# A change to a kernel

A Trainium2 kernel in raw Bass. Each change is traced through the code before it is run; then its result is given, and at the end why.

## The inputs

From the reference program:

~~~python
D_MODEL = 1024
BATCH = 1
SEQ = 256
DEPTH = 1
HEAD_DIM = 64
ROPE_DIM = HEAD_DIM // 4
ROPE_THETA = 500000.0
DIFF_HEADS = 4
DIFF_V_DIM = 2 * HEAD_DIM
NSA_HEADS = 8
NSA_KV_HEADS = 2
NSA_GROUP = NSA_HEADS // NSA_KV_HEADS
N_BRANCH = 3
CMP_BLOCK = 32
CMP_STRIDE = 16
CMP_HIDDEN = 4 * HEAD_DIM
SEL_BLOCK = 64
SEL_TOP_N = 16
WINDOW = 512
D_FF = 2816
Q_BLOCK = 128
SEL_Q_CHUNK = 64
MIX_WIDTH = DIFF_HEADS * DIFF_V_DIM + NSA_HEADS * HEAD_DIM
IN_SIZES = (DIFF_HEADS * 2 * HEAD_DIM, DIFF_HEADS * 2 * HEAD_DIM, DIFF_HEADS * DIFF_V_DIM,
            NSA_HEADS * HEAD_DIM) + (NSA_KV_HEADS * HEAD_DIM,) * 6 + (NSA_HEADS * N_BRANCH,)
IN_WIDTH = sum(IN_SIZES)
EPS = 1e-6
NEG_INF = -1e30
FORCE_SCORE = 1e9
DEPTH_2 = 2
ATTN_HEADS = 16
ATTN_KV_HEADS = 4
ATTN_GROUP = ATTN_HEADS // ATTN_KV_HEADS
ATTN_HEAD_DIM = 64
ATTN_Q_DIM = ATTN_HEADS * ATTN_HEAD_DIM
ATTN_KV_DIM = ATTN_KV_HEADS * ATTN_HEAD_DIM
ATTN_IN_DIM = ATTN_Q_DIM + 2 * ATTN_KV_DIM
WINDOW_2 = 128
def setup_inputs(seed=0):
    out = dict(first_inputs(seed))
    for name, value in second_inputs(seed + 1).items():
        if name != "x":
            out[name + "_2"] = value
    return out
def setup_inputs(seed=0):
    import zlib
    import numpy as np
    out = dict(_drawn_inputs(seed))
    spreads = {}
    factors = {'lambda_k1': 8.0,
     'lambda_q2': 8.0,
     'cmp_pe_k': 8.0,
     'attn_q_gain_2': 7.648,
     'attn_k_gain_2': 8.0,
     'gdn_norm_2': 3.486,
     'ffn_conv_b_2': 5.572,
     'attn_sinks_2': 8.0}
    for name, (base, spread) in spreads.items():
        noise = np.random.default_rng([zlib.crc32(name.encode()), seed]).standard_normal(out[name].shape)
        drawn = base * np.exp(spread * noise) if base else spread * noise
        out[name] = jnp.asarray(drawn.astype(out[name].dtype))
    for name, factor in factors.items():
        out[name] = (out[name] * factor).astype(out[name].dtype)
    return out
~~~

## The kernel

This version passes the check below. Parts that the changes do not touch are left out, as marked.

~~~python
from contextlib import ExitStack
import numpy as _np
import concourse.bass as bass
from concourse import mybir
SEQ, D = 256, 1024
ITEM = 2048
EPS = 1e-6
NEG = -1e30
MIX_Q_ORDER = [0, 4, 1, 5, 2, 6, 3, 7]
ATT_Q_ORDER = [8 * p + 4 * a + j for p in range(2) for j in range(4) for a in range(2)]
ATT_HEADS = [4 * g + h for g in range(4) for h in (0, 2, 1, 3)]
LEVELS = [1, 2, 4, 8, 16, 32, 64]
# ... lines 13 to 17 left out
COUNTS = [("ff1", 33), ("mix_in", 15), ("mix_out", 4), ("ff2", 33), ("att_in", 6), ("att_out", 4),
# ... lines 19 to 24 left out
TURNS = ["ff1", "mix_in", "mix_out", "ff2", "att_in", "att_out", "glu1", "gdn_qkv", "gdn_out0", "gdn_out1", "glu2"]
NORMS = ["ff1", "mix_in", "ff2", "att_in", "glu1", "gdn_qkv", "glu2"]
# ... lines 27 to 29 left out
def two_blocks(nc, ins, out):
# ... lines 31 to 33 left out
    with ctx:
        def sb(name, shape, dt=f32):
            return ctx.enter_context(nc.sbuf_tensor(name, shape, dt))
        def sem(name):
            return ctx.enter_context(nc.semaphore(name))
# ... lines 39 to 41 left out
        aT_hi = sb("aT_hi", [128, 8, SEQ], f32r)
        aT_lo = sb("aT_lo", [128, 8, SEQ], f32r)
        with nc.sbuf_tensor("z_silu", [128, 8, 512], f32) as z_silu:
            pass
        hT_hi = sb("hT_hi", [128, 8, SEQ], f32r)
        hT_lo = sb("hT_lo", [128, 8, SEQ], f32r)
# ... lines 48 to 56 left out
        def columns(buffer, table, name):
            at = 0
            for n, width in table.items():
                if n == name:
                    return buffer[:, at:at + width]
                at += width
# ... lines 63 to 75 left out
        bank = [ctx.enter_context(nc.psum_tensor(f"bank{i}", [128, 512], f32)) for i in range(8)]
        used = [0]
        def room(*shape):
            n = 1
            for s in shape:
                n *= s
            at = used[0]
            used[0] += n
            assert used[0] <= 15232, used[0]
            flat = arena[:, at:at + n]
            if len(shape) == 1:
                return flat
            names = "abcd"[:len(shape)]
            sizes = {c: s for c, s in zip(names[1:], shape[1:])}
            return flat.rearrange(f"p ({' '.join(names)}) -> p {' '.join(names)}", **sizes)
        used[0] = 0
        f_gate = room(2, SEQ)
        f_tanh = room(2, SEQ)
# ... lines 94 to 103 stand in the diff
        kc_diag = room(2, 16)
        v_cmp = room(128)
        v_diag = room(8, 64)
        cmp_s = room(2, 8, 16)
        mixed = room(1024)
        c_expT = room(2, 128)
        c_sums = expoT
        c_mask = room(2, 16)
        used[0] = 0
        qkv = room(2, 4096)
        qkT = room(16, SEQ)
        g_work = room(5, 512)
# ... lines 116 to 124 left out
        at = [0]
        def small(*shape):
# ... lines 127 to 129 left out
            at[0] += n
            assert at[0] <= 800, at[0]
            flat = stat[:, at[0] - n:at[0]]
# ... lines 133 to 165 left out
        post_gain_loaded, stored = sem("post_gain_loaded"), sem("stored")
        w_hi_done, w_lo_done, item_done = sem("w_hi_done"), sem("w_lo_done"), sem("item_done")
        dve_step, act_step, pool_step = sem("dve_step"), sem("act_step"), sem("pool_step")
        x_ready = sem("x_ready")
        squares_ready, variance_ready, rstd_ready = sem("squares_ready"), sem("variance_ready"), sem("rstd_ready")
        rows_ready, turned, turned_hi, turned_lo = sem("rows_ready"), sem("turned"), sem("turned_hi"), sem("turned_lo")
        gate_scaled, gate_conv, gate_tanh = sem("gate_scaled"), sem("gate_conv"), sem("gate_tanh")
        hid_ready, hid_hi, hid_lo = sem("hid_ready"), sem("hid_hi"), sem("hid_lo")
        y_done = sem("y_done")
# ... lines 175 to 180 stand in the diff
        gates_ready, gates_tanh = sem("gates_ready"), sem("gates_tanh")
        scores_ready, neg_max_ready, expo_ready = sem("scores_ready"), sem("neg_max_ready"), sem("expo_ready")
        expo_turned, expoT_ready, pv_done = sem("expo_turned"), sem("expoT_ready"), sem("pv_done")
        expo_normed = sem("expo_normed")
        sink_args, sink_expo = sem("sink_args"), sem("sink_expo")
        diff_squares, diff_normed, diff_turned = sem("diff_squares"), sem("diff_normed"), sem("diff_turned")
        c_twice, c_rows, c_rows_turned = sem("c_twice"), sem("c_rows"), sem("c_rows_turned")
        c_turned, c_copied, c_blocks = sem("c_turned"), sem("c_copied"), sem("c_blocks")
        c_gelu_arg, c_tanh, c_hidden = sem("c_gelu_arg"), sem("c_tanh"), sem("c_hidden")
# ... lines 190 to 204 left out
        r_state, r_state_copied, r_read, r_rhs = sem("r_state"), sem("r_state_copied"), sem("r_read"), sem("r_rhs")
        r_out, r_out_read = sem("r_out"), sem("r_out_read")
        z_tanh, z_used = sem("z_tanh"), sem("z_used")
        o_last = sem("o_last")
        o_squares, o_variance, o_rstd, o_normed = sem("o_squares"), sem("o_variance"), sem("o_rstd"), sem("o_normed")
        lam_args, lam_expo, trig_args, trig_done = sem("lam_args"), sem("lam_expo"), sem("trig_args"), sem("trig_done")
        HEADS = {"mix_in": [], "att_in": []}
        for n in range(8):
            HEADS["mix_in"].append((n % 4, 4 + n % 4, n // 4, 1792 + 128 * (n % 4), None, n % 4))
# ... lines 214 to 220 stand in the diff
        GROUPS = {n: [(0, 4 * g, 4) for g in range(len(h) // 4)] + [(1, 2 * g, 2) for g in range(len(h) // 2)]
                  for n, h in HEADS.items()}
        GROUPS["mix_in"][6:10] = [(1, 0, 2), (1, 4, 2), (1, 2, 2), (1, 6, 2)]
        UNITS = {name: [n for n, (t, h0, _) in enumerate(groups) if name == "att_in" or h0 >= 4]
                 for name, groups in GROUPS.items()}
        GROUPS_BEFORE = {"mix_in": 0, "att_in": len(GROUPS["mix_in"])}
        UNITS_BEFORE = {"mix_in": 0, "att_in": len(UNITS["mix_in"])}
        BANK_UNITS = {"mix_out": [None, None, 13, 15], "att_out": [len(UNITS["mix_in"]) + n for n in (6, 8, 10, 12)]}
# ... lines 229 to 234 stand in the diff
        def nsa_scale(k):
            return P("subln") if k < 4 else C("ones")[:, 0:1]
        def squares_of(p):
            return mixed[:, 512 * (p % 2):512 * (p % 2) + 512].rearrange("p (t c) -> p t c", t=2)
        turns_before = {name: n for n, name in enumerate(t for t in TURNS if t not in ("mix_out", "att_out"))}
        def turned_bank(name, j):
            return bank[4 + j] if name in NORMS or name == "gdn_out0" else bank[j]
        def heads_squared(t):
            return proj[:, t, 0:512]
# ... lines 244 to 287 left out
        def _(pe):
            def exact(to, w, left, start, stop, moving_w=False):
                w_parts, l_parts = w, left
                pairs = [(w_parts[0], l_parts[0]), (w_parts[0], l_parts[1]), (w_parts[1], l_parts[0])]
                for n, (a, b) in enumerate(pairs):
                    lhsT, rhs = (b, a) if moving_w else (a, b)
                    last = nc.tensor.matmul(to, lhsT, rhs, start=start and n == 0, stop=stop and n == 2)
# ... lines 295 to 297 left out
            def left(k, a=0, b=SEQ):
# ... lines 299 to 301 left out
            def turn_rows(name, source):
                def turn(t, k):
                    to = turned_bank(name, k // 2)[:, 256 * (k % 2) + 128 * t:256 * (k % 2) + 128 * t + 128]
                    return nc.tensor.transpose(to, source[:, t, 128 * k:128 * k + 128], ident)
# ... lines 306 to 321 left out
            def ffn(name):
                n_tiles, conv, f0 = FFNS[name]
                turn_rows(name, xn)
                def tile(f, i, q):
# ... lines 326 to 328 left out
                    to = bank[4 + f % 4]
                    for part in range(2):
                        for k in range(8):
                            at = 1024 * part + 128 * k
                            if f == 0 and part == 0 and k % 2 == 0:
                                pe.wait_ge(turned_lo, turn(name) + k // 2 + 1)
                            last = exact(to[:, 256 * part:256 * part + 256], weights(i, at, at + 128), left(k),
# ... lines 336 to 350 left out
            def first_use(i, kk, first):
                for name in ("mix_in", "att_in", "gdn_qkv"):
                    if i == FIRST[name] and first and kk % 2 == 0:
                        pe.wait_ge(turned_lo, turn(name) + kk // 2 + 1)
            def project_small(a, b):
                for kk in range(8):
                    last = exact(bank[7][0:b - a, 0:SEQ], (ws_hi[:, kk, a:b], ws_lo[:, kk, a:b]), left(kk),
# ... lines 358 to 383 left out
            def turn_heads(layer, b, to):
                before = HEAD_BANKS[layer][1]
                pe.wait_ge(heads_ready, before + b + 1)
                if b >= len(to):
                    pe.wait_ge(heads_copied, before + b + 1 - len(to))
                for j in range(2):
                    for t in range(2):
                        at = 128 * (2 * b + j)
                        last = nc.tensor.transpose(bank[to[b % len(to)]][:, 256 * j + 128 * t:256 * j + 128 * t + 128],
                                                   proj[:, t, at:at + 128], ident)
                last.then_inc(heads_turned, 1)
            def project_block(i, n, count_before):
                pe.wait_ge(w_lo_done, i + 1)
                if n >= 3:
                    pe.wait_ge(copied, count_before + n - 2)
# ... lines 399 to 405 left out
            def attention(layer):
                groups, base, units, u_base = GROUPS[layer], GROUPS_BEFORE[layer], UNITS[layer], UNITS_BEFORE[layer]
                def scores(n):
                    t, h0, count = groups[n]
                    width = 512 // count
                    to = score_bank[n % 3]
                    if n >= 3:
                        pe.wait_ge(expo_ready, base + n - 2)
                    mask = 0 if t == 0 else (2 if layer == "att_in" else 1)
# ... lines 415 to 423 stand in the diff
                    n = units[u]
                    pe.wait_ge(expo_normed, base + n + 1)
                    if u >= 1:
                        pe.wait_ge(expoT_ready, u_base + u)
                    for b in range(4):
                        last = nc.tensor.transpose(bank[6][:, 128 * b:128 * b + 128],
                                                   expo[:, n % 3, 128 * b:128 * b + 128], ident)
                    last.then_inc(expo_turned, 1)
                def values(u):
                    t, h0, count = groups[units[u]]
                    pe.wait_ge(expoT_ready, u_base + u + 1)
                    if layer == "mix_in" and h0 < 8:
                        for c in range(count):
                            _, _, _, v, _, head = HEADS[layer][h0 + c]
                            for kt in range(t + 1):
                                s = 128 * ((t + 1) * c + kt)
                                last = nc.tensor.matmul(bank[t][:, 128 * head:128 * head + 128],
                                                        expoT[:, u % 2, s:s + 128], proj[:, kt, v:v + 128],
# ... lines 442 to 458 stand in the diff
                u = 0
                for n in range(len(groups)):
                    if n == units[u]:
                        turn_expo(u)
                    if n + 3 < len(groups):
                        scores(n + 3)
                    if n == units[u]:
                        if u >= 1:
                            values(u - 1)
                        u += 1
                    if layer == "mix_in" and n == 14:
                        for t in range(2):
                            pe.wait_ge(diff_normed, t + 1)
                        for j in range(2):
                            for k in (2 * j, 2 * j + 1):
                                for t in range(2):
                                    at = 256 * (k % 2) + 128 * t
                                    last = nc.tensor.transpose(bank[j][:, at:at + 128],
# ... lines 477 to 479 left out
            def mixer_projection():
                for p, b in enumerate(MIX_ORDER):
                    i = FIRST["mix_in"] + p
# ... lines 483 to 494 left out
                    if p == 1:
                        project_small(0, 24)
                        pe.wait_ge(c_twice, 1)
                        for kv in range(2):
                            for g in range(2):
                                for t in range(2):
                                    at = 512 * t + 256 * kv + 128 * g
                                    last = nc.tensor.transpose(
                                        bank[kv][:, 256 * g + 128 * t:256 * g + 128 * t + 128],
                                        mixed[:, at:at + 128], ident)
# ... lines 505 to 509 left out
                    if p in TURN_AT:
                        turn_heads("mix_in", TURN_AT.index(p), [7])
                    if p == 9:
                        pe.wait_ge(c_rows, 2)
                        for kv in range(2):
                            for h in range(2):
                                at = 512 + 256 * kv + 128 * h
                                last = nc.tensor.transpose(bank[2][:, 64 * kv + 32 * h:64 * kv + 32 * h + 30],
                                                           mixed[0:30, at:at + 128], ident[0:30, 0:30])
                        last.then_inc(c_rows_turned, 1)
                    if p == 10:
                        compressed_products()
                    if p == 11:
                        pe.wait_ge(c_values, 1)
                        nc.tensor.matmul(bank[2][:, 0:128], C("spread")[0:15, :], v_cmp[0:15, :],
                                         start=True, stop=True).then_inc(c_spread, 1)
                    if p == 12:
                        pe.wait_ge(c_operands, 1)
                        pe.wait_ge(heads_copied, 6)
# ... lines 529 to 535 stand in the diff
                        for t in range(2):
                            pe.wait_ge(c_probs, t + 1)
                            last = nc.tensor.transpose(bank[2][:, 128 * t:128 * t + 128],
                                                       cmp_s[:, t].rearrange("p h c -> p (h c)"), ident)
                        last.then_inc(c_probs_turned, 1)
                pe.wait_ge(c_probsT, 1)
                for k in range(4):
                    for t in range(2):
                        nc.tensor.matmul(bank[2 + k // 2][:, 256 * (k % 2) + 128 * t:256 * (k % 2) + 128 * t + 128],
                                         v_diag.rearrange("p h c -> p (h c)")[:, 128 * k:128 * k + 128],
                                         c_expT[:, t, :], start=k % 2 == 0 and t == 0, stop=False)
                pe.wait_ge(heads_copied, 7)
                pe.wait_ge(copied, 11)
# ... lines 549 to 560 left out
            def attention_projection():
                for p in range(6):
                    project_block(FIRST["att_in"] + p, p, 11)
                    if p >= 2:
                        turn_heads("att_in", p - 2, [3, 7])
                turn_heads("att_in", 4, [3, 7])
                pe.wait_ge(heads_copied, 12)
                pe.wait_ge(copied, 17)
            def z_part(b, first, last_one):
                for c in range(first, last_one):
# ... lines 571 to 580 left out
            def convolved():
                def rows(j):
# ... lines 583 to 591 left out
                def back(j):
# ... lines 593 to 595 left out
                    for n in range(2):
                        for t in range(2):
                            at = 128 * (2 * j + n)
                            last = nc.tensor.transpose(
                                bank[3 + 4 * (j % 2)][:, 256 * n + 128 * t:256 * n + 128 * t + 128],
                                qkv[:, t, at:at + 128], ident)
                    last.then_inc(g_qk_turned, 1)
                for k in range(16):
# ... lines 604 to 606 left out
                    for n in range(2):
                        for kk in range(8):
                            at = 256 * kk + 128 * n
                            first_use(FIRST["gdn_qkv"] + k, kk, n == 0)
                            last = exact(bank[4 + k % 3][:, 256 * n:256 * n + 256],
                                         weights(FIRST["gdn_qkv"] + k, at, at + 128), left(kk), kk == 0, kk == 7)
# ... lines 613 to 624 left out
                    if k >= 2:
                        rows(k - 2)
# ... lines 627 to 630 left out
                rows(14)
                pe.wait_ge(g_qk_copied, 8)
                z_part(0, 0, 8)
                rows(15)
            def delta(b):
                tok = [slice(0, 128), slice(128, 256)]
                col = [slice(128 * c, 128 * c + 128) for c in range(4)]
# ... lines 638 to 642 left out
                for t in range(2):
                    rows, prods = bank[4 * t], bank[4 * t + 1]
                    for c in range(4):
                        g_row = decay[:, t, 4 * b + c:4 * b + c + 1].broadcast_to((128, 128))
                        nc.tensor.matmul(rows[:, col[c]], g_row, C("upto"), start=True, stop=True)
# ... lines 648 to 667 left out
                for n in range(1, len(LEVELS)):
                    for t in range(2):
                        at = 12 * b + 2 * (n - 1) + t
# ... lines 671 to 713 left out
                for to, first in ((4, 8), (5, 0)):
                    for c in range(2):
                        two = slice(256 * c, 256 * c + 256)
                        last = nc.tensor.matmul(bank[to][:, two], qkT[:, first + 2 * b + c, tok[1]], state[:, two],
# ... lines 718 to 734 left out
            turn_rows("mix_in", xn)
            pe.wait_ge(setup_done, 3)
            mixer_projection()
            attention("mix_in")
            project_out("mix_out")
            ffn("ff2")
            turn_rows("att_in", xn)
            attention_projection()
            attention("att_in")
# ... lines 744 to 756 left out
        def _(act):
            done = [0]
            def link(instruction):
                done[0] += 1
                instruction.then_inc(act_step, 1)
                act.wait_ge(act_step, done[0])
            def split(i, r=0):
# ... lines 764 to 768 left out
                nc.scalar.activation(w_hi[:, i % 3, :], raw[:, i % 3, :], ACT.Copy).then_inc(w_hi_done, 1)
            def turn_out(name, scale, banks=range(4)):
                hi = hT_hi if name == "gdn_out1" else aT_hi
                for j in banks:
                    source = turned_bank(name, j)
# ... lines 774 to 781 left out
                    for k in range(0, 2, step):
                        last = nc.scalar.activation(
                            hi[:, 2 * j + k:2 * j + k + step, :].rearrange("p a c -> p (a c)"),
                            source[:, 256 * k:256 * (k + step)], ACT.Copy, scale=scale(2 * j + k))
# ... lines 786 to 806 left out
            def ffn(name):
                n_tiles, conv, f0 = FFNS[name]
                pre_norm(name)
                def tile(f, i, q):
# ... lines 811 to 813 left out
                    if conv:
# ... lines 815 to 817 left out
                        nc.scalar.activation(f_gate[:, f % 2, :], gate, ACT.Identity,
                                             scale=at_tile(tap, f, q, 2), bias=at_tile(bias, f, q))\
# ... lines 820 to 822 left out
                    nc.scalar.activation(f_tanh[:, f % 2, :], tanh_of, ACT.Tanh, scale=0.5).then_inc(gate_tanh, 1)
                    split(i + 3, 2 * q)
                    act.wait_ge(hid_ready, f0 + f + 1 + 4 * q)
                    nc.scalar.activation(hT_hi[:, f % 4, :], f_hid[:, f % 2, :], ACT.Copy).then_inc(hid_hi, 1)
# ... lines 827 to 840 left out
                for y in range(4):
                    results_done(name, y // 2)
                    nc.scalar.activation(xn[:, y // 2, 512 * (y % 2):512 * (y % 2) + 512], bank[y][:, :], ACT.Square,
                                         accum_out=sumsq[:, y:y + 1]).then_inc(y_squares, 1)
            def copy_block(i, n, block):
                act.wait_ge(item_done, i + 1)
                nc.scalar.activation(proj[:, :, 256 * block:256 * block + 256],
                                     bank[4 + n % 3][:, :].rearrange("p (t c) -> p t c", t=2), ACT.Copy)\
                    .then_inc(copied, 1)
# ... lines 850 to 858 stand in the diff
                    if b < 11:
                        copy_block(i, projections(p), b)
                    split(i + 3)
                    if p == 1:
                        for kv in range(2):
                            act.wait_ge(c_turned, kv + 1)
                            rows = bank[kv][:, :].rearrange("p (g c) -> p g c", g=2)
                            nc.scalar.activation(blockT[0:64, kv, :, :], rows[0:64, :, :], ACT.Copy)
                            nc.scalar.activation(blockT[64:128, kv, :, 0:255], rows[64:128, :, 1:256], ACT.Copy)\
                                .then_inc(c_copied, 1)
                    if p == 2:
                        act.wait_ge(gates_ready, 1)
                        nc.scalar.activation(gates, bank[7][:, 0:64].rearrange("p (t c) -> p t c", t=2)[:, :, 0:24],
                                             ACT.Tanh, scale=0.5).then_inc(gates_tanh, 1)
                    if p in TURN_AT:
                        copy_heads("mix_in", TURN_AT.index(p), [7])
                    if p == 9:
                        act.wait_ge(c_gelu_arg, 1)
                        nc.scalar.activation(hidden2[:, :, 0:30], hidden2[:, :, 0:30], ACT.Tanh,
                                             scale=0.7978845608028654).then_inc(c_tanh, 1)
# ... lines 879 to 882 left out
            def attention_projection():
                for p in range(6):
                    i = FIRST["att_in"] + p
                    copy_block(i, p, p)
                    if p < 5:
                        act.wait_ge(copied, 11 + p + 1)
                        if p >= 2:
                            act.wait_ge(head_sums, p - 1)
                        nc.scalar.activation(squares_of(p), proj[:, :, 256 * p:256 * p + 256], ACT.Square)\
                            .then_inc(head_squares, 1)
                    split(i + 3)
                    if p >= 2:
                        copy_heads("att_in", p - 2, [3, 7])
                copy_heads("att_in", 4, [3, 7])
            def splits(first, n):
                for i in range(first, first + n):
# ... lines 899 to 902 left out
            def attention(layer):
                groups, base, units, u_base = GROUPS[layer], GROUPS_BEFORE[layer], UNITS[layer], UNITS_BEFORE[layer]
                def exponentials(n):
                    t, h0, count = groups[n]
                    width = 512 // count
# ... lines 908 to 910 left out
                    for c in range(count):
                        cols = slice(width * c, width * c + width)
                        last = nc.scalar.activation(expo[:, n % 3, cols], score_bank[n % 3][:, cols], ACT.Exp,
                                                    bias=neg_max[:, t, h0 + c:h0 + c + 1],
                                                    accum_out=total[:, t, h0 + c:h0 + c + 1])
                    last.then_inc(expo_ready, 1)
                    if layer == "att_in":
                        act.wait_ge(sink_args, n + 1)
                        sinks = coef[:, t, 16 + h0:16 + h0 + count]
# ... lines 920 to 922 left out
                for n in range(len(groups)):
                    if n in units:
# ... lines 925 to 928 left out
                        nc.scalar.activation(expoT[:, u % 2, :], bank[6][:, :], ACT.Copy)\
# ... lines 930 to 932 left out
                    if layer == "mix_in" and n in (3, 10):
                        diff_squared(n // 10)
                    if layer == "mix_in" and n == 15:
                        turn_out("mix_out", nsa_scale, range(2))
            def convolved():
                taps = P("gdn_conv").rearrange("p (f t) -> p f t", t=4)
                for k in range(16):
# ... lines 940 to 942 left out
                    for n in range(2):
                        last = nc.scalar.activation(g_conv[k % 3][:, 256 * n:256 * n + 256],
                                                    bank[4 + k % 3][:, 256 * n:256 * n + 256], ACT.Copy,
                                                    scale=taps[:, 2 * k + n, 3:4])
# ... lines 947 to 951 left out
                    nc.scalar.activation(g_tanh[k % 2], g_conv[k % 3], ACT.Tanh, scale=0.5).then_inc(g_tanh_ready, 1)
# ... lines 953 to 966 left out
            def rows_out(j):
                act.wait_ge(g_rows_turned, j + 1)
                nc.scalar.activation(qkv[:, :, 256 * j:256 * j + 256],
                                     bank[j % 3][:, :].rearrange("p (t c) -> p t c", t=2), ACT.Copy, scale=0.5)\
# ... lines 971 to 977 left out
            def heads_back(j):
                act.wait_ge(g_qk_turned, j + 1)
                nc.scalar.activation(qkT[:, 2 * j:2 * j + 2, :],
                                     bank[3 + 4 * (j % 2)][:, :].rearrange("p (j c) -> p j c", j=2), ACT.Copy)\
                    .then_inc(g_qk_copied, 1)
            def gates_exp():
                act.wait_ge(g_soft_args, 1)
                link(nc.scalar.activation(soft[:, :, 0:16], soft[:, :, 0:16], ACT.Exp))
                nc.scalar.activation(soft[:, :, 16:32], ba[:, :, 0:16], ACT.Tanh, scale=0.5)
                nc.scalar.activation(rate, P("a_log"), ACT.Exp)
                nc.scalar.activation(soft[:, :, 0:16], soft[:, :, 0:16], ACT.Ln, bias=1.0).then_inc(g_soft_done, 1)
            def split_half(i, h):
                act.wait_ge(slot_loaded[i % 3], 16 * (i // 3 + 1))
                act.wait_ge(item_done, i - 2)
                at = slice(1024 * h, 1024 * h + 1024)
                last = nc.scalar.activation(w_hi[:, i % 3, at], raw[:, i % 3, at], ACT.Copy)
                if h:
                    last.then_inc(w_hi_done, 1)
            def z_gate(i):
                act.wait_ge(item_done, FIRST["gdn_z"] + i + 1)
                nc.scalar.activation(z_silu[:, i, :], bank[3 + 4 * (i % 2)][:, :], ACT.Tanh, scale=0.5)\
# ... lines 999 to 1003 left out
            def delta(b):
                for t in range(2):
                    act.wait_ge(d_diff, 2 * b + t + 1)
                    nc.scalar.activation(level[t][0], level[t][0], ACT.Exp, scale=-1.0).then_inc(d_exp, 1)
                if b:
                    z_gate(2 * b - 1)
                for t in range(2):
                    act.wait_ge(d_mats_turned, 2 * b + t + 1)
                    nc.scalar.activation(low_T[t], bank[4 * t + 2][:, :], ACT.Copy)
                    nc.scalar.activation(qk_T[t], bank[4 * t][:, :], ACT.Copy).then_inc(d_mats_T, 1)
                for t in range(2):
                    act.wait_ge(d_first_turned, 2 * b + t + 1)
                    nc.scalar.activation(inv[t], bank[4 * t][:, :], ACT.Copy).then_inc(d_first_T, 1)
                for n in range(1, len(LEVELS)):
                    for t in range(2):
                        act.wait_ge(d_prod, 12 * b + 2 * (n - 1) + t + 1)
                        nc.scalar.activation(prod[t], bank[4 * t][:, :], ACT.Copy).then_inc(d_prod_copied, 1)
# ... lines 1021 to 1029 left out
                for t in range(2):
                    act.wait_ge(r_new, 2 * b + t + 1)
                    nc.scalar.activation(level[0][t], bank[2 + 4 * t][:, :], ACT.Copy).then_inc(r_new_copied, 1)
                    if t == 0:
                        act.wait_ge(r_state, b + 1)
                        nc.scalar.activation(level[1][0], bank[0][:, :], ACT.Copy).then_inc(r_state_copied, 1)
            def set_up():
                act.wait_ge(par_loaded, 32)
                nc.scalar.activation(ws_hi[:, :, :], P("small").rearrange("p (k c) -> p k c", c=56), ACT.Copy)\
# ... lines 1039 to 1043 left out
                nc.scalar.activation(trig[:, 2, :], trig[:, 0, :], ACT.Sin, scale=0.5).then_inc(trig_done, 1)
# ... lines 1045 to 1047 left out
            pre_norm("mix_in")
            mixer_projection()
            attention("mix_in")
# ... lines 1051 to 1055 left out
            pre_norm("att_in")
            attention_projection()
            attention("att_in")
# ... lines 1059 to 1068 left out
            turn_out("gdn_out0", lambda k: P("gdn_norm"))
            turn_out("gdn_out1", lambda k: P("gdn_norm"))
            split(FIRST["gdn_z"] + 10)
            splits(FIRST["gdn_out"], 7)
            ffn("glu2")
        @block.gpsimd
        def _(pool):
            steps = [0]
            def link(instruction):
# ... lines 1078 to 1083 stand in the diff
                    .then_inc(rstd_ready, 1)
            def load_post_gain(n):
                if n:
                    pool.wait_ge(x_ready, 2 * n)
                pool.dma_start(post_gain[:, :], ins["post_gains"][n:n + 1, :].broadcast_to((128, D)))\
                    .then_inc(post_gain_loaded, 16)
            link(nc.gpsimd.memset(half, -0.5))
            load_post_gain(0)
            powers = [0]
            def power_of(value, result):
                power(powers[0], value, result)
                powers[0] += 1
            def pre_norm():
                for t in range(2):
                    power_of(rstd[:, t:t + 1], rstd[:, t:t + 1])
            def post_norm():
                pre_norm()
            def norm_heads():
                for p in range(5):
                    pool.wait_ge(head_sums, p + 1)
                    r = head_rstd[:, 8 * p:8 * p + 8]
                    link(nc.gpsimd.tensor_tensor(r, r, half[:, 0:1].broadcast_to(r.shape), ALU.pow))
                    v = proj[:, :, 256 * p:256 * p + 256].rearrange("p t (h d) -> p t h d", d=64)
# ... lines 1107 to 1113 left out
            def gate_heads(b):
                root_heads(b)
                pool.wait_ge(o_rstd, b + 1)
                v = qkv[:, :, 2048 + 512 * b:2560 + 512 * b].rearrange("p t (h d) -> p t h d", h=4)
                link(nc.gpsimd.tensor_tensor(v, v, spread(r16[:, :, 4 * b:4 * b + 4], 128, 3), ALU.mult))
                pool.wait_ge(z_used, 2 * b + 2)
                for n in range(2):
                    o = qkv[:, :, 2048 + 512 * b + 256 * n:2304 + 512 * b + 256 * n]
                    last = nc.gpsimd.tensor_tensor(o, o, z_silu[:, 2 * b + n, :].rearrange("p (t c) -> p t c", t=2),
# ... lines 1123 to 1131 stand in the diff
            pre_norm()
            load_post_gain(2)
# ... lines 1134 to 1139 stand in the diff
                pool.wait_ge(g_variance, j + 1)
                r = qk_rstd[:, 4 * j:4 * j + 4]
                link(nc.gpsimd.tensor_tensor(r, r, half[:, 0:1].broadcast_to(r.shape), ALU.pow))
                v = qkv[:, :, 256 * j:256 * j + 256].rearrange("p t (h d) -> p t h d", h=2)
                nc.gpsimd.tensor_tensor(v, v, spread(r.rearrange("p (t h) -> p t h", t=2), 128, 3), ALU.mult)\
                    .then_inc(g_normed, 1)
            for b in range(4):
                for t in range(2):
                    pool.wait_ge(d_exp, 2 * b + t + 1)
# ... lines 1149 to 1174 left out
        def _(dve):
            chain = [0]
            def link(instruction):
                chain[0] += 1
                instruction.then_inc(dve_step, 1)
                dve.wait_ge(dve_step, chain[0])
# ... lines 1181 to 1187 left out
            def power_of(instruction):
                powers[0] += 1
                instruction.then_inc(variance_ready, 1)
                dve.wait_ge(rstd_ready, powers[0])
            def turn_out(name, scale, banks=range(4)):
                n = TURNS.index(name)
                hi, lo = (hT_hi, hT_lo) if name == "gdn_out1" else (aT_hi, aT_lo)
                for j in banks:
                    source = turned_bank(name, j)
                    dve.wait_ge(turned_hi, 4 * n + j + 1)
                    step = 1 if name in NORMS else 2
                    for k in range(0, 2, step):
                        tiles = slice(2 * j + k, 2 * j + k + step)
                        last = nc.vector.scalar_tensor_tensor(
                            lo[:, tiles, :].rearrange("p a c -> p (a c)"), source[:, 256 * k:256 * (k + step)],
                            scale(2 * j + k), hi[:, tiles, :].rearrange("p a c -> p (a c)").bitcast(f32),
# ... lines 1204 to 1221 left out
            def post_norm(layer, n, factor):
# ... lines 1223 to 1232 left out
                for t in range(2):
                    dve.wait_ge(rstd_ready, root)
                    for h in range(2):
                        c = slice(512 * h, 512 * h + 512)
# ... lines 1237 to 1286 left out
            def rope(b, cos, sin):
                v = proj[:, :, 256 * b:256 * b + 256].rearrange("p t (h d) -> p t h d", d=64)
                x1, x2 = v[:, :, :, 0:8], v[:, :, :, 8:16]
                at = 64 * (b % 3)
                parts = [rot[:, a, at:at + 64].rearrange("p (t h d) -> p t h d", t=2, d=8) for a in range(4)]
                cos, sin = spread(cos, 4, 2), spread(sin, 4, 2)
                for to, a, c in zip(parts, (x1, x2, x2, x1), (cos, sin, cos, sin)):
                    last = nc.vector.tensor_tensor(to, a, c, ALU.mult)
                link(last)
                nc.vector.tensor_tensor(x1, parts[0], parts[1], ALU.subtract)
                nc.vector.tensor_tensor(x2, parts[2], parts[3], ALU.add).then_inc(heads_ready, 1)
            def mixer_projection():
                table = C("rope").rearrange("p (f t c) -> p f t c", f=2, t=2)
                for p, b in enumerate(MIX_ORDER):
# ... lines 1301 to 1304 left out
                    split(FIRST["mix_in"] + p + 3)
                    if b < 7:
                        dve.wait_ge(copied, projections(p) + 1)
                        rope(b, table[:, 0], table[:, 1])
                    if p == 0:
                        dve.wait_ge(copied, 1)
                        for t in range(2):
                            last = nc.vector.tensor_copy(
                                mixed[:, 512 * t:512 * t + 512].rearrange("p (a m d) -> p a m d", a=4, m=2),
                                spread(proj[:, t, 2304:2560].rearrange("p (a d) -> p a d", a=4), 2))
                        last.then_inc(c_twice, 1)
                    if p == 1:
                        dve.wait_ge(small_product, 1)
                        nc.vector.tensor_copy(small_T[0:24, :], bank[7][0:24, 0:SEQ]).then_inc(small_copied, 1)
# ... lines 1319 to 1331 left out
                    if p in (6, 8):
                        kv = (p - 6) // 2
                        dve.wait_ge(item_done, FIRST["mix_in"] + p + 1)
# ... lines 1335 to 1352 left out
            def attention_projection():
                for p in range(6):
                    if p:
                        dve.wait_ge(head_normed, p)
                        v = proj[:, :, 256 * p - 256:256 * p].rearrange("p t (h d) -> p t h d", d=64)
# ... lines 1358 to 1366 left out
                    split(FIRST["att_in"] + p + 3)
            def attention(layer):
                groups, base, units, u_base = GROUPS[layer], GROUPS_BEFORE[layer], UNITS[layer], UNITS_BEFORE[layer]
                def maximum(n):
                    t, h0, count = groups[n]
                    dve.wait_ge(scores_ready, base + n + 1)
                    to = neg_max[:, t, h0:h0 + count]
                    last = nc.vector.tensor_reduce(to, score_bank[n % 3][:, :].rearrange("p (h c) -> p h c", h=count),
                                                   AX.X, ALU.max, negate=True)
                    if layer == "att_in":
                        link(last)
                        last = nc.vector.tensor_tensor(to, to, neg_sinks[:, h0:h0 + count], ALU.min)
                    last.then_inc(neg_max_ready, 1)
                    if layer == "att_in":
                        dve.wait_ge(neg_max_ready, base + n + 1)
                        nc.vector.tensor_tensor(coef[:, t, 16 + h0:16 + h0 + count], P("sinks")[:, h0:h0 + count],
                                                to, ALU.add).then_inc(sink_args, 1)
                def normalise(n):
                    t, h0, count = groups[n]
                    r = coef[:, t, h0:h0 + count]
                    if layer == "att_in":
                        dve.wait_ge(sink_expo, n + 1)
                        link(nc.vector.tensor_tensor(r, total[:, t, h0:h0 + count],
                                                     coef[:, t, 16 + h0:16 + h0 + count], ALU.add))
                        link(nc.vector.reciprocal(r, r))
                    else:
                        dve.wait_ge(expo_ready, base + n + 1)
                        link(nc.vector.reciprocal(r, total[:, t, h0:h0 + count]))
                        link(nc.vector.tensor_tensor(r, r, head_weight[:, t, h0:h0 + count], ALU.mult))
# ... lines 1396 to 1405 left out
                for n in range(len(groups)):
# ... lines 1407 to 1410 left out
                    if layer == "mix_in" and n in (6, 13):
                        diff_norm(n // 13)
                    if layer == "mix_in" and n == 16:
# ... lines 1414 to 1470 left out
            def convolved():
                taps = P("gdn_conv").rearrange("p (f t) -> p f t", t=4)
                for k in range(16):
                    dve.wait_ge(g_scaled, k + 1)
                    for back in (1, 2, 3):
                        for n in range(2):
                            to = g_conv[k % 3][:, 256 * n + back:256 * n + 256]
                            last = nc.vector.scalar_tensor_tensor(to, bank[4 + k % 3][:, 256 * n:256 * n + 256 - back],
                                                                  taps[:, 2 * k + n, 3 - back:4 - back], to,
# ... lines 1480 to 1488 left out
                    if k == 0:
                        dve.wait_ge(small_product, 2)
                        nc.vector.tensor_copy(small_T[0:32, :], bank[7][0:32, 0:SEQ]).then_inc(small_copied, 1)
# ... lines 1492 to 1524 left out
            def split_half(i, h):
                dve.wait_ge(w_hi_done, i + 1)
                at = slice(1024 * h, 1024 * h + 1024)
                last = nc.vector.tensor_tensor(w_lo[:, i % 3, at], raw[:, i % 3, at], w_hi[:, i % 3, at].bitcast(f32),
# ... lines 1529 to 1531 left out
            def z_gate(i):
                dve.wait_ge(z_tanh, i + 1)
                nc.vector.scalar_tensor_tensor(z_silu[:, i, :], z_silu[:, i, :], 1.0, bank[3 + 4 * (i % 2)][:, :],
# ... lines 1535 to 1544 left out
            def delta(b):
                h = 4 * b
                col = [slice(128 * c, 128 * c + 128) for c in range(4)]
# ... lines 1548 to 1607 left out
            def set_up():
# ... lines 1609 to 1615 left out
                for m in (1, 2):
                    rows = masks[:, m, :].rearrange("p (h a c) -> p h a c", h=2, a=2)
                    if m == 2:
                        nc.vector.tensor_copy(rows[:, :, 0, :], spread(C("before"), 2, 1))
                    nc.vector.tensor_copy(rows[:, :, 1, :], spread(C("causal"), 2, 1)).then_inc(setup_done, 1)
# ... lines 1621 to 1651 left out
            pre_norm("mix_in")
            mixer_projection()
            attention("mix_in")
# ... lines 1655 to 1660 left out
            pre_norm("att_in")
            attention_projection()
            attention("att_in")
# ... lines 1664 to 1678 left out
            for half_of in range(2):
                o = qkv[:, :, 3584 + 256 * half_of:3840 + 256 * half_of]
                last = nc.vector.tensor_tensor(o, o, z_silu[:, 6 + half_of, :].rearrange("p (t c) -> p t c", t=2), ALU.mult)
# ... lines 1682 to 1703 left out
def _column_items(w):
    out = []
    for block in _pack_columns(w, 256):
        for h in range(block.shape[1] // 8):
            out.append(block[:, 8 * h:8 * h + 8].reshape(128, ITEM))
# ... lines 1709 to 1733 left out
def _parameters(a, small):
    def rows(v):
# ... lines 1736 to 1743 left out
    p = {
# ... lines 1745 to 1753 left out
        "lambdas": rows(_np.concatenate([a["lambda_q1"], a["lambda_k1"], a["lambda_q2"], a["lambda_k2"]], 1)),
        "qk_gain": rows(_np.concatenate([a["attn_q_gain_2"], a["attn_k_gain_2"]], 1)),
        "sinks": rows(a["attn_sinks_2"][0, ATT_HEADS]),
        "a_log": rows(a["gdn_a_log_2"]),
        "dt_bias": rows(a["gdn_dt_bias_2"]),
# ... lines 1759 to 1787 left out
def kernel(**inputs):
# ... lines 1789 to 1792 left out
    arrays = {
# ... lines 1794 to 1796 left out
        "x": a["x"].reshape(SEQ, D),
# ... lines 1798 to 1804 left out
    out = nc.dram_tensor("out", (SEQ, D), mybir.dt.float32, kind="ExternalOutput").ap()
    two_blocks(nc, ins, out)
    r = _run(nc, [arrays], core_ids=[0])
    return r.results[0]["out"].reshape(1, SEQ, D)
~~~

## The check

Each version is built for the chip and then run in the instruction-level simulator with its race detector on. The run must end, and the outputs must be finite and agree with the reference within bounds. A version can fail by a data race, a semaphore race, a deadlock, NaN or inf, wrong values, a read of memory that it has not written, or a refusal by the build. The simulator fills memory that was never written with NaN and refuses most reads of bytes that still belong to an earlier tile.

## Change 1, to the kernel above

~~~diff
--- before.py
+++ after.py
@@ -94,10 +94,13 @@
         f_hid = room(2, SEQ)
         used[0] = 0
         proj = room(2, 2816)
-        heads = room(14, SEQ)
+        heads = room(12, SEQ)
         expo = room(3, 512)
         expoT = room(2, 512)
+        shared_at = used[0]
         rot = room(4, 224)
+        used[0] = shared_at
+        v_pad = room(2, 2, 320)
         blockT = expo[:, 0:2, :].rearrange("p a (g c) -> p a g c", g=2)
         hidden = room(4, 32)
         hidden2 = room(4, 32)
@@ -175,6 +178,7 @@
         y_squares, conv_step, silu_step = sem("y_squares"), sem("conv_step"), sem("silu_step")
         setup_hi, setup_done = sem("setup_hi"), sem("setup_done")
         copied = sem("copied")
+        keys_zeroed, v_padded = sem("keys_zeroed"), sem("v_padded")
         heads_ready, heads_turned, heads_copied = sem("heads_ready"), sem("heads_turned"), sem("heads_copied")
         head_squares, head_sums, head_normed = sem("head_squares"), sem("head_sums"), sem("head_normed")
         small_product, small_copied = sem("small_product"), sem("small_copied")
@@ -214,7 +218,7 @@
         for branch in range(2):
             for n in ATT_HEADS[0:8]:
                 g = n // 4
-                HEADS["mix_in"].append((8 + n % 4, 12 + branch, g, 2560 + 128 * branch + 64 * g, 2 + g, n % 4))
+                HEADS["mix_in"].append((4 + n % 4, 12 + branch, g, 2560 + 128 * branch + 64 * g, 2 + g, n % 4))
         for n in ATT_HEADS:
             HEADS["att_in"].append((4 * (n // 8) + n % 4, 8 + n // 8, n // 4 % 2, 1280 + 64 * (n // 4), n // 4, n % 4))
         HEAD_BANKS = {"mix_in": ([0.125, 0.125, 1.0, 1.0, 0.125, 0.125, 1.0], 0), "att_in": ([0.125] * 4 + [1.0], 7)}
@@ -229,6 +233,10 @@
         score_bank = [bank[4], bank[5], bank[7]]
         def projections(p):
             return sum(b < 11 for b in MIX_ORDER[:p])
+        def padded_key(layer, k, half_of):
+            if layer == "mix_in" and k < 8:
+                return z_silu[:, 2 + 4 * half_of + (k - 4) // 2, 256 * (k % 2):256 * (k % 2) + 256]
+            return heads[:, 8 + 2 * (k % 4 if layer == "mix_in" else k - 8) + half_of, :]
         def c_block(buffer, kv):
             tiles = buffer[:, 2 * kv:2 * kv + 2, :].rearrange("p a (b c) -> p (a b) c", c=32)
             return tiles
@@ -415,9 +423,9 @@
                     nc.tensor.matmul(to[:, :], ident_b[:, :], masks[:, mask, :], start=True, stop=False)
                     for c in range(count):
                         q, k, half_of, _, _, _ = HEADS[layer][h0 + c]
-                        rows = slice(64 * half_of, 64 * half_of + 64)
                         last = nc.tensor.matmul(to[:, width * c:width * c + width],
-                                                heads[rows, q, 128 * t:128 * t + 128], heads[rows, k, 0:width],
+                                                heads[:, q, 128 * t:128 * t + 128],
+                                                padded_key(layer, k, half_of)[:, 0:width],
                                                 start=False, stop=c == count - 1)
                     last.then_inc(scores_ready, 1)
                 def turn_expo(u):
@@ -442,17 +450,20 @@
                                                         start=kt == 0, stop=kt == t)
                         last.then_inc(pv_done, 1)
                         return
+                    pe.wait_ge(v_padded, 1 if layer == "mix_in" else 2)
                     starts = layer == "att_in"
                     ends = starts or (h0 >= 16 and t == 1)
                     for c in range(0, count, 2):
                         _, _, _, v, b, head = HEADS[layer][h0 + c]
-                        rows = slice(64 * (head % 2), 64 * (head % 2) + 64)
-                        to = bank[b][rows, :].rearrange("p (k c) -> p k c", k=2)[:, :, 128 * t:128 * t + 128]
+                        v = (v - (1280 if layer == "att_in" else 2560)) // 64
+                        side = 128 * (v % 2) + (0 if head % 2 else 64)
+                        to = bank[b][:, :].rearrange("p (k c) -> p k c", k=2)[:, :, 128 * t:128 * t + 128]
                         both = expoT[:, u % 2, 512 // count * c:512 // count * (c + 2)]
                         both = both.rearrange("p (k a c) -> p k a c", k=2, c=128)
                         for kt in range(t + 1):
-                            last = nc.tensor.matmul(to, proj[:, kt, v:v + 64], both[:, :, kt, :],
-                                                    start=starts and kt == 0, stop=ends and kt == t)
+                            last = nc.tensor.matmul(to, v_pad[:, kt, v // 2, side:side + 128], both[:, :, kt, :],
+                                                    start=starts and head % 2 == 0 and kt == 0,
+                                                    stop=ends and head % 2 == 1 and kt == t)
                     last.then_inc(pv_done, 1)
                 for n in range(3):
                     scores(n)
@@ -529,7 +540,7 @@
                         for t in range(2):
                             for j in range(4):
                                 last = nc.tensor.matmul(bank[t][:, 32 * j:32 * j + 32],
-                                                        heads[:, 8 + j, 128 * t:128 * t + 128],
+                                                        heads[:, 4 + j, 128 * t:128 * t + 128],
                                                         kc_diag.rearrange("p g c -> p (g c)"), start=True, stop=True)
                             last.then_inc(c_scores, 1)
                     if p == 14:
@@ -850,9 +861,20 @@
             def copy_heads(layer, b, banks):
                 scales, before = HEAD_BANKS[layer]
                 act.wait_ge(heads_turned, before + b + 1)
-                nc.scalar.activation(heads[:, 2 * b:2 * b + 2, :],
-                                     bank[banks[b % len(banks)]][:, :].rearrange("p (j c) -> p j c", j=2),
-                                     ACT.Copy, scale=scales[b]).then_inc(heads_copied, 1)
+                source = bank[banks[b % len(banks)]][:, :].rearrange("p (j c) -> p j c", j=2)
+                if layer == "mix_in" and b in (2, 3):
+                    to = [z_silu[:, 2 * a + b, :].rearrange("p (j c) -> p j c", j=2) for a in (0, 2)]
+                elif b == len(scales) - 1:
+                    to = [heads[:, 8 + a:11 + a:2, :] for a in range(2)]
+                else:
+                    at = 2 * b if b < 2 or layer == "att_in" else 2 * b - 4
+                    nc.scalar.activation(heads[:, at:at + 2, :], source, ACT.Copy, scale=scales[b])\
+                        .then_inc(heads_copied, 1)
+                    return
+                act.wait_ge(keys_zeroed, 1)
+                nc.scalar.activation(to[0][0:64], source[0:64], ACT.Copy, scale=scales[b])
+                nc.scalar.activation(to[1][64:128], source[64:128], ACT.Copy, scale=scales[b])\
+                    .then_inc(heads_copied, 1)
             def mixer_projection():
                 for p, b in enumerate(MIX_ORDER):
                     i = FIRST["mix_in"] + p
@@ -1078,6 +1100,15 @@
                 steps[0] += 1
                 instruction.then_inc(pool_step, 1)
                 pool.wait_ge(pool_step, steps[0])
+            def pad_values(heads_before, blocks_before, first):
+                pool.wait_ge(heads_ready, heads_before)
+                link(nc.gpsimd.memset(v_pad, 0.0))
+                pool.wait_ge(copied, blocks_before)
+                for t in range(2):
+                    last = nc.gpsimd.tensor_copy(
+                        v_pad[:, t, :, 64:320].rearrange("p a (g c) -> p a g c", g=2)[:, :, :, 0:64],
+                        proj[:, t, first:first + 256].rearrange("p (a g c) -> p a g c", a=2, g=2))
+                last.then_inc(v_padded, 1)
             def power(n, value, result):
                 pool.wait_ge(variance_ready, n + 1)
                 nc.gpsimd.tensor_tensor(result, value, half[:, 0:1].broadcast_to(result.shape), ALU.pow)\
@@ -1123,9 +1154,16 @@
                                                    ALU.mult)
                 last.then_inc(o_normed, 1)
             pre_norm()
+            pool.wait_ge(rstd_ready, 2)
+            link(nc.gpsimd.memset(z_silu[64:128, 2:4, :], 0.0))
+            link(nc.gpsimd.memset(z_silu[0:64, 6:8, :], 0.0))
+            link(nc.gpsimd.memset(heads[64:128, 8:11:2, :], 0.0))
+            nc.gpsimd.memset(heads[0:64, 9:12:2, :], 0.0).then_inc(keys_zeroed, 1)
+            pool.wait_ge(keys_zeroed, 1)
             post_norm()
             pre_norm()
             load_post_gain(1)
+            pad_values(7, 11, 2560)
             for t in range(2):
                 power_of(r16[:, t, 0:4], r16[:, t, 0:4])
             post_norm()
@@ -1134,6 +1172,7 @@
             post_norm()
             pre_norm()
             norm_heads()
+            pad_values(12, 17, 1280)
             pre_norm()
             pre_norm()
             for j in range(8):
~~~

### Trace

1. Hunks in order.
 - Arena: `heads` 14 to 12 tiles, `v_pad = room(2, 2, 320)` laid over `rot`.
 - Semaphores: `keys_zeroed`, `v_padded`.
 - `HEADS["mix_in"]`: NSA queries move from tiles 8-11 to 4-7.
 - `padded_key`: keys come from `z_silu` tiles 2, 3, 6, 7 or `heads` tiles 8-11.
 - `scores`: contraction over 128 partitions. `values`: 128 output rows from `v_pad`, new start/stop flags.
 - Compressed scores read `heads[:, 4 + j]`.
 - `copy_heads`: three destinations, two half copies for keys.
 - Pool: `pad_values`, four memsets, two calls.

2. Space. `heads` shrinks by 512 elements, and the shared region grows from 896 to 2*2*320 = 1280, up 384. Everything after it starts 128 elements lower, so `used[0] <= 15232` still holds. `heads` spans 5632 to 8704, and tiles 8-11 span 7680 to 8704.

3. Do the key copies land where `padded_key` reads? Mixer b=2 writes `z_silu[:, 2 * a + b]` for a=0, 2, tiles 2 and 6; b=3 writes 3 and 7. The reader with k=4, half 0 takes tile 2, columns 0:256; k=5 takes tile 2, 256:512; k=6, half 1 takes 2+4+1=7, columns 0:256; k=7, half 1 takes 7, 256:512. These match. Block 6 writes `heads[:, 8:11:2]` (8, 10) and `heads[:, 9:12:2]` (9, 11). The reader with k=12 gives 8+half, and k=13 gives 10+half. In att_in b=4, k=8 gives 8+half and k=9 gives 10+half. Good.

4. Queries: b=0,1 fill tiles 0-3; b=4,5 have at = 2b-4 = 4, 6, so tiles 4-7, matching `4 + n % 4` and `heads[:, 4 + j]`. In att_in b=0..3 fill 0-7, which `4*(n//8)+n%4` reads.

5. Zeros. Half 0 copies `source[0:64]` and the memsets clear 64:128 of `z_silu` 2:4 and `heads` 8, 10; half 1 is the reverse. All 128 rows of every key tile are thus defined, and the other half's query rows are finite projections, so the extra products are exact zeros. `act.wait_ge(keys_zeroed, 1)` precedes the copies; the first three memsets are linked and the last increments `keys_zeroed`. The second half copy carries the `heads_copied` increment, and ScalarE is strict FIFO, so both halves are covered.

6. Is the `z_silu` storage free? Its context closes at once, so `hT_hi` (8 KiB) and `hT_lo` (8 KiB) are taken to lie over its 16 KiB: tiles 2:4 are `hT_hi` 4-7, tiles 6:8 are `hT_lo` 4-7. The FFN writes `hT_hi[:, f % 4, :]`, only 0-3. `gdn_out1` uses all of hT and comes much later. The early memset during ff1 therefore meets no FFN access.

7. Do the zeros in `heads` 8-11 survive until att_in? ff2 uses `f_tanh`, `f_hid`, arena 512 to 1536, inside `proj`. Mixer writes to 8-11 leave the zero halves alone. `qkv` is used after att_in. They survive. Whether `set_up` borrows that arena range as scratch is in omitted lines.

8. Value windows. `v_pad` is zero, v0, zero, v1, zero in 64-column pieces: the copy fills 64:128 and 192:256. For an even head with v even, side = 64 gives v then zero, rows 0-63. An odd head has side = 0: zero then v, rows 64-127. With v odd: 192:320 and 128:256, within 320. Mixer v = 2560+128*branch+64*g gives index 2*branch+g, which matches `(a g c)`; att_in v = 1280+64*group gives 0..3, also matching.

9. Accumulation bits. In att_in, t=0, group 0 holds heads 0,2,1,3. c=0 is even and kt=0 starts: bits cleared, 128 rows written. c=2 is head 1, no start, so it adds onto zero rows 64-127 and adds zero to rows 0-63. t=1, h0=0 is even: start at kt=0, then kt=1 adds. The PSUM page of the Trainium skill states that a start clears bits over the whole bank, not data; the t=0 columns are already complete and get no further matmul. h0=2 (heads 1,3) only adds and stops at kt=1. In the mixer, `v_diag` matmuls wrote all rows of banks 2 and 3 with start only at k even, t=0; later values add. The stop now falls on h0=18 and 22, both before `BANK_UNITS` 13 and 15 are reached: group 15 is unit 12, count 13; group 17 is unit 14, count 15.

10. `v_pad` against `rot`. Could memset overwrite `rot` while DVE reads it? Mixer calls `rope` for b<7, seven times, and `heads_ready` is incremented by each final add. The subtract before it is earlier in the strict FIFO. `pool.wait_ge(heads_ready, 7)` therefore follows all seven ropes' reads. Together they use columns 0:192 of 224. The spare 32 columns may serve the compressed keys in the omitted lines; their order relative to the seventh rope is not printed, so no fault can be shown.

11. att_in ropes overwrite `v_pad` bytes that mixer `values` read: the att_in projection follows `pv_done`, mix_out and ff2, so it is ordered. The second pad waits `heads_ready` 12 = 7+5 and `copied` 17 = 11+6. `link` waits for the memset before the copies, also across Q7 cores. The second copy's increment stands for both: each Q7 core works through its own share in order, and completion takes all eight cores.

12. Deadlock? Pool waits for `heads_ready` 7 and `copied` 11 before the r16 powers. PE, ACT and DVE reach those in the projection, and the preceding mixer pre_norm is already served. PE's `v_padded` wait is met first at h0=8, with Pool depending on nothing from attention. `keys_zeroed` depends only on ff1's pre_norm. In att_in `norm_heads` precedes the pad, and the glu1 powers come later. No cycle.

13. Operand rules. Pool touches only SBUF; its copy has three free dimensions. ScalarE reads PSUM partitions 0:64 and 64:128 and writes the same ones. Matmul outputs stay within a bank, with 256 columns, and moving and stationary operands both start at partition 0. `proj` columns read by Pool are guarded by `copied`.

14. Weighing: addresses, zero halves, flags and counts agree. The riskiest new access is the `v_pad` memset over `rot`, closed for the printed ropes by `pool.wait_ge(heads_ready, heads_before)`; the residual risk is a race with an unprinted user of `rot` or of early arena scratch. The forecast is a pass.

Verdict before the run: it passes the check (chance of passing: 77 in 100).

### Result

The version passed the check. It also gave the right result on a Trainium2 chip.

## Why change 1 passed

A near version failed with a data race:

~~~text
RaceCondition: Serialization hazard (Pool instruction with Q7 core 0 writing SBUF partitions 64-79 then Pool instruction with Q7 core 4 writing SBUF partitions 64-79): the earlier instruction is Pool instruction #9 and engine Pool is only synchronized with Pool instructions through #5 when the current instruction issues; two Q7 cores both reading, or both writing, the same 16 SBUF partitions at the same time can corrupt data and hang the Pool engine (seen on trn2 hardware). Make the Pool engine wait for the earlier instruction's completion before it issues the current one.
Earlier instruction:
[cut]
~~~

From that version to this one:

~~~diff
--- before.py
+++ after.py
@@ -453,5 +453,5 @@
                     pe.wait_ge(v_padded, 1 if layer == "mix_in" else 2)
                     starts = layer == "att_in"
-                    ends = h0 >= 16 and t == 1
+                    ends = starts or (h0 >= 16 and t == 1)
                     for c in range(0, count, 2):
                         _, _, _, v, b, head = HEADS[layer][h0 + c]
@@ -464,5 +464,5 @@
                             last = nc.tensor.matmul(to, v_pad[:, kt, v // 2, side:side + 128], both[:, :, kt, :],
                                                     start=starts and head % 2 == 0 and kt == 0,
-                                                    stop=(ends if layer == "mix_in" else head % 2 == 1) and kt == t)
+                                                    stop=ends and head % 2 == 1 and kt == t)
                     last.then_inc(pv_done, 1)
                 for n in range(3):
@@ -1121,8 +1121,4 @@
             link(nc.gpsimd.memset(half, -0.5))
             load_post_gain(0)
-            nc.gpsimd.memset(z_silu[64:128, 2:4, :], 0.0)
-            nc.gpsimd.memset(z_silu[0:64, 6:8, :], 0.0)
-            nc.gpsimd.memset(heads[64:128, 8:11:2, :], 0.0)
-            nc.gpsimd.memset(heads[0:64, 9:12:2, :], 0.0).then_inc(keys_zeroed, 1)
             powers = [0]
             def power_of(value, result):
@@ -1159,4 +1155,10 @@
                 last.then_inc(o_normed, 1)
             pre_norm()
+            pool.wait_ge(rstd_ready, 2)
+            link(nc.gpsimd.memset(z_silu[64:128, 2:4, :], 0.0))
+            link(nc.gpsimd.memset(z_silu[0:64, 6:8, :], 0.0))
+            link(nc.gpsimd.memset(heads[64:128, 8:11:2, :], 0.0))
+            nc.gpsimd.memset(heads[0:64, 9:12:2, :], 0.0).then_inc(keys_zeroed, 1)
+            pool.wait_ge(keys_zeroed, 1)
             post_norm()
             pre_norm()
~~~

The fragile place is the run of Pool memsets that start at partition 64. By the message, a Pool instruction's Q7 cores count from its operand's start partition. So `z_silu[64:128, 2:4, :]` has core 0 on partitions 64-79, while a 128-partition instruction from 0 has core 4 there. Pool program order does not order those cores, as the GPSIMD page warns.

Here `pool.wait_ge(rstd_ready, 2)` lets the two full-height `pow` results of `pre_norm()` finish first. `link` waits after three of the memsets, and `pool.wait_ge(keys_zeroed, 1)` waits for the last before `post_norm()`. The later `pad_values` instructions start at partition 0, so each core keeps its own partitions.

The near version issued the four memsets unlinked, directly ahead of `pre_norm()`. Its message names a core 0 write of 64-79 (#9), then a core 4 write of 64-79, with Pool synchronized only through #5. The earlier one is likely a `[64:128]` memset and the later one the first `pow` on `rstd`; the details are cut. `pow` waits on `variance_ready`, and nothing printed ties that to the memsets. The message gives the deciding rule.

The `ends`/`stop` edits leave the `att_in` flags equal and concern no Pool instruction.

The trace in hindsight. The forecast was right. Step 5 lists the `link` and `keys_zeroed` waits, but only for the zeros reaching ScalarE; no step asks which Q7 core serves partitions 64-79 in neighbouring Pool instructions, the risk that the near version shows. Step 11 considers Q7 cores only within `pad_values`. Step 13 is false in "with 256 columns": score products at t=0 have 512 // 4 = 128. The window, flag and unit counts in steps 2 to 4, 8 and 9 recount correctly. Step 6 rested on assumed placement, steps 7 and 10 on left-out lines; the pass, in the simulator and on the chip, shows no fault from the early scratch or from the rest of `rot`.

To carry over. When Pool instructions on a partition slice starting at 64 are added beside full-height ones, check that a completion wait stands both before and after them, since the same partitions then belong to different Q7 cores.
